# A change to a kernel

A Trainium2 kernel in raw Bass. Each change is traced through the code before it is run; then its result is given, and at the end why.

## The inputs

From the reference program:

~~~python
D_MODEL = 2048
BATCH = 1
SEQ = 512
DEPTH = 1
CHUNK = 64
Q_BLOCK = 128
N_MIXERS = 3
N_HEADS = 4
HEAD_DIM = 256
ATTN_WIDTH = N_HEADS * HEAD_DIM
DIFF_QK_DIM = HEAD_DIM // 2
D_FF = -(-8 * D_MODEL // (3 * 256)) * 256
RMS_EPS = 1e-6
DIFF_EPS = 1e-5
ALIBI_MAX_EXP = 8.0
HI = lax.Precision.HIGHEST
kernel_name = "chunk_causal_hybrid_fox_stickbreak_diffattn"
_drawn_inputs = setup_inputs
def setup_inputs(seed: int = 0) -> dict:
    key = jax.random.key(seed)
    keys = jax.random.split(key, 20)
    D, H, A = D_MODEL, N_HEADS, ATTN_WIDTH
    n_fox = len(range(0, DEPTH, N_MIXERS))
    n_sb = len(range(1, DEPTH, N_MIXERS))
    n_diff = len(range(2, DEPTH, N_MIXERS))
    def nrm(i, shape, scale):
        return jax.random.normal(keys[i], shape, jnp.float32) * scale
    return {
        "x": nrm(0, (BATCH, SEQ, D), 1.0),
        "norm_mix": 1.0 + nrm(1, (DEPTH, D), 0.02),
        "fox_w_in": nrm(2, (n_fox, D, 3 * A + H), D ** -0.5),
        "fox_b_f": 2.0 + nrm(3, (n_fox, H), 0.5),
        "fox_w_out": nrm(4, (n_fox, A, D), A ** -0.5),
        "sb_w_in": nrm(5, (n_sb, D, 3 * A), D ** -0.5),
        "sb_w_out": nrm(6, (n_sb, A, D), A ** -0.5),
        "diff_w_in": nrm(7, (n_diff, D, 3 * A), D ** -0.5),
        "diff_lambda_q1": nrm(8, (n_diff, DIFF_QK_DIM), 0.1),
        "diff_lambda_k1": nrm(9, (n_diff, DIFF_QK_DIM), 0.1),
        "diff_lambda_q2": nrm(10, (n_diff, DIFF_QK_DIM), 0.1),
        "diff_lambda_k2": nrm(11, (n_diff, DIFF_QK_DIM), 0.1),
        "diff_subln": 1.0 + nrm(12, (n_diff, HEAD_DIM), 0.02),
        "diff_w_out": nrm(13, (n_diff, A, D), A ** -0.5),
        "norm_ffn": 1.0 + nrm(14, (DEPTH, D), 0.02),
        "ffn_w_gate_up": nrm(15, (DEPTH, D, 2 * D_FF), D ** -0.5),
        "ffn_w_down": nrm(16, (DEPTH, D_FF, D), D_FF ** -0.5),
        "final_norm": 1.0 + nrm(17, (D,), 0.02),
    }
def setup_inputs(seed=0):
    import zlib
    import numpy as np
    out = dict(_drawn_inputs(seed))
    spreads = {}
    factors = {'norm_mix': 4.331, 'norm_ffn': 4.0, 'final_norm': 2.822}
    for name, (base, spread) in spreads.items():
        noise = np.random.default_rng([zlib.crc32(name.encode()), seed]).standard_normal(out[name].shape)
        drawn = base * np.exp(spread * noise) if base else spread * noise
        out[name] = __import__('jax').numpy.asarray(drawn.astype(out[name].dtype))
    for name, factor in factors.items():
        out[name] = (out[name] * factor).astype(out[name].dtype)
    return out
~~~

## The kernel

This version passes the check below. Parts that the changes do not touch are left out, as marked.

~~~python
from contextlib import ExitStack
import concourse.bass as bass
from concourse import mybir
F32 = mybir.dt.float32
F32R = mybir.dt.float32r
ALU = mybir.AluOpType
ACT = mybir.ActivationFunctionType
AX = mybir.AxisListType.X
P = 128
SLAB = 2048
RAW = 3
RING = 2
BANK = 512
RMS_EPS = 1e-6
FLT_MAX = 3.4028234e38
QK, VV = 4, 2
PER_HEAD = QK + VV
PASSES = ((0, 0), (0, 1), (1, 0))
class At:
    def __init__(self, off, per=0, i=0):
        assert per % (RAW * RING) == 0
        self.off, self.per, self.i = off, per, i
        self.raw, self.ring = off % RAW, off % RING
    def count(self, more=0):
        return self.per * self.i + (self.off + more)
    def landed(self):
        return (16 * (self.per // RAW)) * self.i + 16 * (self.off // RAW + 1)
    def plus(self, j):
        return At(self.off + j, self.per, self.i)
HALF = 256
QK8 = 8
# ... lines 32 to 38 stand in the diff
class Unit:
    def __init__(self, r, u):
        self.r, self.u = r, u
        self.nth = u - PLAIN if r is None else u
        self.first = 8 + 7 * self.nth if r is None else 7 * u
    def part(self, e):
        return counted(G0_PARTS, G_PARTS, self.r, self.first + e + 1)
    def product(self, e):
        return counted(G0_PARTS, G_PARTS, self.r, self.first + e + 1)
    def sums(self, j):
        return counted(2, 8, self.r, 2 * self.nth + j)
    def added_by_dma(self):
        return 16 if self.r is None else 64 * self.r + 16 * (1 + self.nth + 1)
    def combined(self, j):
        return counted(6, 24, self.r, 6 * self.nth + j)
    def copied(self, j):
        return counted(2, 8, self.r, 2 * self.nth + j)
    def taken(self, j):
        return counted(3, 12, self.r, 3 * self.nth + j)
    def silu_before(self):
        return counted(4, 4, self.r, self.u)
    def acts(self):
        return counted(4, 4, self.r, self.u)
    def next(self):
        return Unit(self.r, self.u + 1)
class Down:
    def __init__(self, r, j):
# ... lines 66 to 72 stand in the diff
        return Down(self.r, self.j + 1)
    def count(self, e):
        return counted(SEVENS, SEVENS, self.r, 7 * self.j + e)
    def sums(self, i):
        return counted(4, 4, self.r, 2 * self.j + i)
    def added_by_dma(self):
        return 16 * (self.j + 1) if self.r is None else 32 * self.r + (32 + 16 * (self.j + 1))
    def operands(self, e):
        return counted(7, 7, self.r, e)
    def batch(self):
        return 16 if self.r is None else 16 * self.r + 32
LOADS_0 = {("plain", 0): (2, 1), ("plain", 1): (3, 1), ("plain", 2): (4, 1), ("plain", 3): (5, 1),
           ("plain", 4): (0, 1), ("plain", 5): (1, 1), ("plain", 6): (4, 2), ("plain", 7): (5, 2),
           ("B11", 3): (2, 2), ("B12", 3): (3, 2), ("B22", 3): (4, 3), ("B21", 3): (5, 3)}
SLOT_LOADS_0 = (1, 1, 2, 2, 3, 3)
SLOT_LOADS = (2, 2, 2, 2, 4, 4)
SLOTS = {"B11": (0, 2), "B12": (1, 3), "B22": (4, 4), "B21": (5, 5)}
def fox_layer(nc, x, norm_mix, w_in, b_f, w_out, norm_ffn, w_gu, w_down, norm_out, out):
    _, S, D = x.shape
# ... lines 92 to 94 left out
    F = w_down.shape[1]
# ... lines 96 to 100 left out
    G = 4
    GROUPS = F // P // G
    FFN = 3 * G
    SCALE = HD ** -0.5
    FIRST_WO = PER_HEAD * H
    FIRST_FFN = FIRST_WO + 2 * NC
    SLABS = FIRST_FFN + FFN * GROUPS
    TRI = NT * (NT + 1) // 2 * P
    assert S == BANK and ND * P == SLAB and NC == NT == G == 4 and NH == 2 and GROUPS * G * P == F
    assert FIRST_FFN % RING == 0 and SCALE == 2.0 ** -4
# ... lines 111 to 123 left out
    with ExitStack() as ctx:
# ... lines 125 to 136 left out
        gain_out = placed("gain_out", 56, [P, D])
        scratch = placed("scratch", 104, [P, NT, BANK])
        pack = [placed(f"pack{i}", kb, [P, 1, 8 * HALF]) for i, kb in enumerate((16, 48))]
        down_slot = [placed(f"down_slot{i}", kb, [P, PAIRS, BANK]) for i, kb in enumerate((0, 120, 184, 192, 128, 8))]
        OPERAND_AT = (32, 136, 144, 96, 112, 40, 24)
        operand = [[placed(f"operand{e}_{n}", kb + 4 * part, [P, PAIRS, HALF], F32R) for part, n in enumerate(("hi", "lo"))]
                   for e, kb in enumerate(OPERAND_AT)]
        operand_raw = [placed(f"operand{e}_raw", kb + 4, [P, PAIRS, HALF]) for e, kb in enumerate(OPERAND_AT)]
# ... lines 145 to 191 left out
        pairs = sb("pairs", [P, 2])
# ... lines 193 to 214 left out
        PART_OF = ("B11", "B11", "B11", "B21", "B12", "B22", "B11")
        UNIT_BANKS = ((0, 1, 2, 3), (4, 7, 5, 6))
        def bank_of(at, which):
            return UNIT_BANKS[0 if at.r is None else (at.u + 1) % 2][which]
# ... lines 219 to 223 left out
            return flat(raw)[:, n * PART:(n + 1) * PART]
        third = slot(0)[:, 0:S]
        def ring(r, part, n):
            at = (n + G0_PARTS) % 2 if r is None else n % 2
            return split[part][:, 0, at * PART:(at + 1) * PART]
        def parts(r, more):
            return counted(G0_PARTS, G_PARTS, r, more)
        def place(r, name, i):
            if (name, i) in LOADS_0 and r is None:
                return LOADS_0[name, i]
            n = SLOTS[name][i % 2]
            before = i - G if r is None else i
            return n, (SLOT_LOADS_0[n] if r is None else 0) + (before // 2 if n < 4 else before) + 1
        def wait_loaded(eng, r, name, i):
            n, nth_load = place(r, name, i)
            eng.wait_ge(part_in[n], 16 * nth_load if r is None else (16 * SLOT_LOADS[n]) * r
                        + 16 * (SLOT_LOADS_0[n] + nth_load))
        EIGHTHS = (0, 3, 4, 5, 2, 6, 7)
# ... lines 242 to 248 stand in the diff
            return down_slot[down_place(dn, name)][:, 0:dn.pairs, :].rearrange("p q n -> p (q n)")
        def wait_down_loaded(eng, dn, name):
            n = down_place(dn, name)
            if n < 4:
                eng.wait_ge(down_in[n], dn.batch())
            else:
                eng.wait_ge(down_in[n], dn.added_by_dma())
        def down_ring(dn, part, e):
            return split[part][:, (7 * dn.j + e + 1) % 2, 0:dn.width]
        def down_banks(dn, which):
            first = BANK_PAIRS[(2 * dn.j + which) % 4]
            return ps[:, first:first + 2, :]
        DOWN_SEVEN = ((0, 0, 0, 1), (1, 1, 1, 1), (0, 0, 1, -1), (1, 0, 1, 1), (0, 1, 1, -1), (2, 0, 0, 1), (0, 1, 0, 1))
        def y_pair(dn, e):
            _, half, second, _ = DOWN_SEVEN[e]
            cb = dn.j + 2 * second
            return xres[:, 2 * half:2 * half + 2, cb * BANK:(cb + 1) * BANK]
        def is_last(r):
            return isinstance(r, int) and r == GROUPS - 2
        LAST_UNIT = Unit(GROUPS - 2, G - 1)
        x_in = [sem(f"x_in{i}") for i in range(NT)]
        gain_in = sem("gain_in")
# ... lines 271 to 319 left out
        t_lo = sem("t_lo")
        highs_read = sem("highs_read")
        product = sem("product")
# ... lines 323 to 330 left out
        a_done = sem("a_done")
# ... lines 332 to 380 left out
        def wait_used(eng, at):
# ... lines 382 to 384 left out
            elif n < FIRST_FFN:
                cb, second = divmod(n - FIRST_WO, 2)
                if second:
# ... lines 388 to 395 left out
        def _(sp):
# ... lines 397 to 402 left out
            def load_head(h):
                at = At(0, PER_HEAD, h)
                for j in range(PER_HEAD):
                    a = at.plus(j)
                    col = h * HD + ((j // NH) * A + (j % NH) * P)
                    load(a, tile_of(a, P), w_in_v[:, :, bass.ds(col, P)],
                         first=isinstance(h, int) and j < RAW)
            for tb in range(NT):
                sp.dma_start(xres[:, tb, :], x_v[:, tb, :]).then_inc(x_in[tb], 16)
                if tb == 0:
                    sp.dma_start(gain[:], norm_mix.rearrange("a d -> (a d)").partition_broadcast(P)
                                 ).then_inc(gain_in, 16)
# ... lines 415 to 417 left out
            sp.dma_start(bf_all[:], b_f.rearrange("a h -> (a h)").partition_broadcast(P)).then_inc(bf_in, 16)
            load_head(0)
            with sp.Fori(1, H) as h:
# ... lines 421 to 427 left out
            def load_part(r, name, i):
                n, _ = place(r, name, i)
                if name == "plain":
                    up, second, u = i % 4 >= 2, i % 2, 1 + i // 4
                else:
                    up, second, u = name in ("B12", "B22"), name in ("B21", "B22"), i
                col = u * P + up * F if r is None else (G * P) * r + (G * P + u * P + up * F)
                sp.dma_start(slot(n).rearrange("p (k n) -> p k n", n=P),
                             w_gu_v[:, QK8 * second:QK8 * second + QK8, bass.ds(col, P)]).then_inc(part_in[n], 16)
# ... lines 437 to 439 left out
            def load_after(at):
                more = G - at.u - 1 if is_last(at.r) else 2
                if more > 1:
                    sp.wait_ge(t_lo, at.part(4))
                    load_part(at.r, "B12", at.u + 2)
                if at.r is None:
# ... lines 446 to 450 left out
                if more:
                    sp.wait_ge(t_lo, at.part(5))
                    load_part(at.r, "B22", at.u + 1)
                    sp.wait_ge(t_lo, at.part(6))
                    load_part(at.r, "B21", at.u + 1)
                if more > 1:
                    load_part(at.r, "B11", at.u + 2)
            def load_down(dn, name):
                second = name in ("B21", "B22")
                cb = dn.j + (2 if name in ("B12", "B22") else 0)
                n = down_place(dn, name)
                sp.dma_start(down_slot[n][:, 0:dn.pairs, :],
                             w_down_v[:, bass.ds(dn.first_pair, dn.pairs), int(second), cb * BANK:(cb + 1) * BANK]
                             ).then_inc(down_in[n], 16)
            def load_operand(dn, e):
                sp.dma_start(operand_raw[e][:, 0:dn.pairs, :],
                             a_load[:, bass.ds(dn.first_pair, dn.pairs), EIGHTHS[e], :]).then_inc(operand_in[e], 16)
            def load_after_down(dn):
                last = isinstance(dn.r, int) and dn.r == LAST_BATCH
                more = 1 - dn.j if last else 2
                then = dn.next()
                def operands(*es):
                    if dn.j == 1 and more:
                        for e in es:
                            sp.wait_ge(d_product, dn.count(e) + 1)
                            load_operand(then, e)
                operands(0, 1, 2)
                if more:
                    sp.wait_ge(d_lo, dn.count(4) + 1)
                    load_down(then, "B22")
                if more > 1:
                    load_down(then.next(), "B12")
                operands(3, 4)
                if more:
                    sp.wait_ge(d_lo, dn.count(6) + 1)
                    load_down(then, "B21")
                if more > 1:
                    load_down(then.next(), "B11")
                operands(5, 6)
# ... lines 490 to 493 left out
            for n, name, i in ((1, "B11", 3), (2, "B12", 3), (3, "plain", 6), (4, "plain", 7), (6, "B12", 4),
                               (7, "B22", 3), (8, "B21", 3)):
                sp.wait_ge(t_lo, n)
# ... lines 497 to 500 left out
            sp.wait_ge(t_lo, at.part(4))
            load_part(None, "B12", 5)
            store_pack(0, 0, 4)
            sp.wait_ge(t_lo, at.part(5))
            load_part(None, "B22", 4)
            sp.wait_ge(t_lo, at.part(6))
            load_part(None, "B21", 4)
            load_part(None, "B11", 5)
            with sp.Fori(0, GROUPS - 2) as r:
                for u in range(G):
                    load_after(Unit(r, u))
            for u in range(G):
                load_after(Unit(GROUPS - 2, u))
            at, first, second = LAST_UNIT, Down(None, 0), Down(None, 1)
            for which in range(2):
                sp.wait_ge(stored[which], 16 * (GROUPS - which))
            sp.wait_ge(product, at.product(0))
            load_down(first, "B11")
            load_operand(first, 0)
            sp.wait_ge(product, at.product(1))
            load_down(first, "B12")
            load_operand(first, 1)
            sp.wait_ge(product, at.product(2))
# ... lines 524 to 548 stand in the diff
                    sp.dma_start(out_v[:, tb, q * BANK:(q + 1) * BANK], y(tb, q)).then_inc(out_done, 16)
            sp.wait_ge(out_done, 16 * NT * NC)
        @block.gpsimd
        def _(pool):
            nc.gpsimd.memset(warm, 0.0).then_inc(const_set, 1)
            nc.gpsimd.memset(half[:], -0.5).then_inc(const_set, 1)
            nc.gpsimd.memset(ident[:], 0.0).then_inc(const_set, 1)
            nc.gpsimd.memset(bound[:], FLT_MAX).then_inc(const_set, 1)
            nc.gpsimd.memset(rows[:], 0.0).then_inc(const_set, 1)
            pool.wait_ge(const_set, 5)
            nc.gpsimd.affine_select(out=ident[:], in_=ident[:], compare_op=ALU.not_equal, fill=1.0, base=0,
                                    pattern=[[-1, P]], channel_multiplier=1).then_inc(const_set, 1)
            for part in range(2):
                nc.gpsimd.memset(oT[0][:, part * 4:(part + 1) * 4, :].bitcast(F32), 0.0).then_inc(const_set, 1)
            nc.gpsimd.affine_select(out=bound[:], in_=bound[:], compare_op=ALU.is_ge, fill=-FLT_MAX, base=0,
                                    pattern=[[-1, P]], channel_multiplier=1).then_inc(const_set, 1)
            nc.gpsimd.affine_select(out=rows[:], in_=rows[:], compare_op=ALU.not_equal, fill=1.0, base=0,
                                    pattern=[[-32, H], [-1, 4]], channel_multiplier=1).then_inc(const_set, 1)
            steps = 0
# ... lines 568 to 572 left out
            for norm in range(2):
                for tb in range(NT):
# ... lines 575 to 578 left out
                    else:
                        pool.wait_ge(sq_done, NT + NT * NC * norm - NT + tb + 1)
                        step(nc.gpsimd.tensor_tensor(out=pairs[:], in0=sumsq[:, tb, 0:2], in1=sumsq[:, tb, 2:4],
                                                     op=ALU.add))
                        step(nc.gpsimd.tensor_tensor(out=v1, in0=pairs[:, 0:1], in1=pairs[:, 1:2], op=ALU.add))
# ... lines 584 to 587 left out
                    if tb == 0:
                        pool.wait_ge(gain_in, 16 * (norm + 1))
# ... lines 590 to 594 left out
            def part_by_dma(at, j, into, other, done):
                if at.r is not None or j:
# ... lines 597 to 600 left out
            def unit_sums(at):
                pool.wait_ge(t_sum, at.sums(1))
                wait_loaded(pool, at.r, "B22", at.u)
                part_by_dma(at, 0, "B12", "B22", added3)
                pool.wait_ge(t_lo, at.part(2))
                wait_loaded(pool, at.r, "B21", at.u)
                part_by_dma(at, 1, "B11", "B21", added4)
            unit_sums(Unit(None, PLAIN))
            with pool.Fori(0, GROUPS - 2) as r:
                for u in range(G):
                    unit_sums(Unit(r, u))
            for u in range(G):
                unit_sums(Unit(GROUPS - 2, u))
            pool.wait_ge(part_turns, 2 * (GROUPS * G - PLAIN))
            def add_by_dma(dn, i):
                if dn.r is not None or dn.j or i:
                    pool.wait_ge(turns, counted(4, 4, dn.r, 2 * dn.j + i))
                into, other = (("B12", "B22"), ("B11", "B21"))[i]
                if i:
                    pool.wait_ge(d_lo, dn.count(2) + 1)
                else:
                    pool.wait_ge(d_sum, dn.sums(1))
                wait_down_loaded(pool, dn, other)
                nc.gpsimd.tensor_tensor(out=turn_of[:], in0=half[:], in1=half[:], op=ALU.add).then_inc(turns, 1)
                pool.dma_start(down_part(dn, into), down_part(dn, other), accum_op=ALU.add
                               ).then_inc((d_added3, d_added4)[i], 16)
# ... lines 627 to 636 stand in the diff
                    pool.wait_ge(sq_done, squared(q, tile))
                    block_of = y(2 * half_of + tile, cb)
                    nc.gpsimd.tensor_tensor(out=block_of, in0=block_of, in1=gain_out[:, cb * BANK:(cb + 1) * BANK],
                                            op=ALU.mult).then_inc(weighted, 1)
            def mean_of_three(tb):
                v1 = var[:, tb:tb + 1]
                step(nc.gpsimd.tensor_tensor(out=v1, in0=sumsq[:, tb, 0:1], in1=sumsq[:, tb, 2:3], op=ALU.add))
                step(nc.gpsimd.tensor_tensor(out=v1, in0=v1, in1=sumsq[:, tb, 3:4], op=ALU.add))
                step(nc.gpsimd.tensor_scalar(v1, v1, 1.0 / D, RMS_EPS, ALU.mult, ALU.add))
            last = Down(LAST_BATCH, 0)
            add_by_dma(last, 0)
            add_by_dma(last, 1)
            pool.wait_ge(gain_in, 16 * 3)
            weigh(0)
            weigh(1)
            weigh(2)
            add_by_dma(last.next(), 0)
            weigh(3)
            add_by_dma(last.next(), 1)
# ... lines 656 to 669 left out
        def _(act):
# ... lines 671 to 713 left out
            def head(at, h, before=None):
                fresh = before is None
# ... lines 716 to 770 left out
            with act.Fori(1, H) as h:
# ... lines 772 to 783 left out
            act.dma_start(gain[:], norm_ffn.rearrange("a d -> (a d)").partition_broadcast(P)).then_inc(gain_in, 16)
# ... lines 785 to 814 left out
            def part_hi(r, n, source):
                if r is None and n < 2:
                    wait_used(act, At(FIRST_FFN))
                else:
                    act.wait_ge(highs_read, parts(r, n - 1))
                    act.wait_ge(t_lo, parts(r, n - 1))
# ... lines 821 to 824 left out
            def sum_hi(at, e):
# ... lines 826 to 829 left out
                else:
                    act.wait_ge(t_sum, at.sums(e))
                part_hi(at.r, at.first + e, slot(place(at.r, PART_OF[e], at.u)[0]))
            def copy_first(at):
                act.wait_ge(product, at.product(0))
                if at.r is None:
                    act.wait_ge(a_done, PLAIN)
# ... lines 837 to 840 left out
            def copy_second(at):
                act.wait_ge(product, at.product(1))
                if at.r is not None:
# ... lines 844 to 847 left out
            def take_gate_before(at):
                act.wait_ge(product, at.product(-1))
# ... lines 850 to 853 left out
            def copy_plain(f, source):
                act.wait_ge(a_done, f + 1)
                nc.scalar.activation(pack[f // 2][:, 0, (0, 6 * HALF, 0)[f]:(0, 6 * HALF, 0)[f] + S], source,
                                     ACT.Copy).then_inc(a_copied, 1)
            def unit(at):
                end = is_last(at.r) and at.u == G - 1
                if at.r is not None:
# ... lines 861 to 863 left out
                if at.r is not None:
# ... lines 865 to 868 left out
                plain_hi(at.r, at.first + 3, "B21", at.u)
# ... lines 870 to 872 left out
                act.wait_ge(product, at.product(3))
                act.wait_ge(a_done, at.acts())
# ... lines 875 to 878 left out
                act.wait_ge(product, at.product(5))
                take_left(cc[:, 0:HALF], bank_of(at, 2))
                if end:
                    down_hi(Down(None, 0), 0)
                    split_operand(Down(None, 0), 0)
                else:
                    sum_hi(at.next(), 1)
            def down_hi(dn, e):
                if e in (1, 2):
                    act.wait_ge(d_sum, dn.sums(e))
# ... lines 889 to 894 left out
                if dn.r is None and dn.j == 0 and e < 2:
                    act.wait_ge(product, LAST_UNIT.product((5, 6)[e]))
# ... lines 897 to 900 left out
            def split_operand(dn, e):
                act.wait_ge(operand_in[e], dn.batch())
                nc.scalar.activation(operand[e][0][:, 0:dn.pairs, :], operand_raw[e][:, 0:dn.pairs, :],
                                     ACT.Copy).then_inc(operand_hi, 1)
            def square_y(q):
                half_of, cb = COMPLETE[q]
                dn = Down(LAST_BATCH, q // 4)
# ... lines 908 to 914 left out
            def down(dn):
                last = isinstance(dn.r, int) and dn.r == LAST_BATCH
                end = last and dn.j == 1
                then = dn.next()
                def operands_of(batch, e):
                    if batch is not None:
                        split_operand(batch, e)
                now, later = dn if dn.j == 0 else None, then if dn.j == 1 and not last else None
                down_hi(dn, 2)
                operands_of(now, 5)
                down_hi(dn, 3)
                operands_of(now, 6)
                down_hi(dn, 4)
                operands_of(later, 0)
                down_hi(dn, 5)
                operands_of(later, 1)
                if last:
                    square_y(4 * dn.j)
                down_hi(dn, 6)
                operands_of(later, 2)
                if last:
                    square_y(4 * dn.j + 1)
                if not end:
                    down_hi(then, 0)
                    operands_of(later, 3)
                    if last:
                        square_y(4 * dn.j + 2)
                    down_hi(then, 1)
                    operands_of(later, 4)
                if last and not end:
                    square_y(4 * dn.j + 3)
# ... lines 946 to 971 left out
            act.wait_ge(product, 2)
# ... lines 973 to 975 left out
                fourth_piece(i)
            act.wait_ge(product, 6)
            nc.scalar.activation(third, ps[:, GU[0][0], :], ACT.Silu).then_inc(silu_done, 1)
            plain_hi(None, 8, "B11", 3)
            sum_hi(Unit(None, 3), 1)
            act.wait_ge(product, 8)
            copy_plain(0, ga[:])
            copy_plain(1, cc[:])
            unit(Unit(None, PLAIN))
            with act.Fori(0, GROUPS - 2) as r:
                for u in range(G):
                    unit(Unit(r, u))
            for u in range(G):
                unit(Unit(GROUPS - 2, u))
            first = Down(None, 0)
            split_operand(first, 1)
            take_gate_before(LAST_UNIT.next())
            gate_before(LAST_UNIT.next())
# ... lines 994 to 1007 stand in the diff
            square_y(7)
            finish(2)
            finish(3)
        @block.vector
        def _(dve):
            def split_lo(at):
                dve.wait_ge(hi_ready, at.count(1))
                nc.vector.tensor_tensor(split[1][:, at.ring, :], raw[:, at.raw, :],
                                        f32(split[0][:, at.ring, :]), ALU.subtract).then_inc(lo_ready, 1)
            def take_hT(norm, tb):
                for q in range(4):
                    n = 4 * NT * norm + 4 * tb + q
                    dve.wait_ge(hT_hi, n + 1)
                    nc.vector.tensor_tensor(turned_to(1, norm, tb, q),
                                            ps[:, turned(norm, tb, q)[0], :].rearrange("p (c t) -> p c t", t=P),
                                            f32(turned_to(0, norm, tb, q)),
                                            ALU.subtract).then_inc(hT_done, 1)
            def normalise(norm, tb):
                dve.wait_ge(rstd_ready, NT * norm + tb + 1)
                if tb == 0:
                    dve.wait_ge(gain_in, 16 * (norm + 1))
# ... lines 1029 to 1070 left out
            def head(at, h, head_col, before=None):
                fresh = before is None
# ... lines 1073 to 1142 left out
            with dve.Fori(1, H) as h:
# ... lines 1144 to 1176 left out
            def finish(tb):
                dve.wait_ge(rstd_ready, NT * 2 + tb + 1)
                dve.wait_ge(gain_in, 16 * 3)
                nc.vector.scalar_tensor_tensor(y(tb, 1), y(tb, 1), rstd[:, tb:tb + 1], gain_out[:, BANK:2 * BANK],
# ... lines 1181 to 1184 left out
            def part_lo(r, n, source):
                dve.wait_ge(t_hi, parts(r, n + 1))
                if r is None and n < 2:
                    wait_used(dve, At(FIRST_FFN))
                else:
                    dve.wait_ge(product, parts(r, n - 1))
                nc.vector.tensor_tensor(ring(r, 1, n), source, f32(ring(r, 0, n)), ALU.subtract).then_inc(t_lo, 1)
# ... lines 1192 to 1198 left out
            def first_sum(at):
                dve.wait_ge(t_lo, at.part(0))
                wait_loaded(dve, at.r, "B12", at.u)
                sum_of(at, "B11", "B12")
            def second_sum(at):
                dve.wait_ge(t_lo, at.part(1))
# ... lines 1205 to 1213 left out
                dve.wait_ge(x_taken, at.taken(0))
                add_right(ga[:, HALF:S], bank_before(at))
            def plain_out(f, into):
                dve.wait_ge(silu_done, f + 1)
                if f:
                    dve.wait_ge(product, 4 * f)
                else:
                    wait_used(dve, At(FIRST_FFN + 1))
                nc.vector.tensor_tensor(into, ps[:, GU[f % 2][1], :], into, ALU.mult).then_inc(a_done, 1)
            def eighth(which, i):
                return pack[which][:, 0, i * HALF:(i + 1) * HALF]
            def packed(which, out, in0, in1, op):
                nc.vector.tensor_tensor(eighth(which, out), eighth(which, in0), eighth(which, in1),
                                        op).then_inc(pack_step, 1)
            def first_of_pair(which, steps):
                packed(which, 2, 0, 1, ALU.subtract)
            def second_of_pair(which, steps):
                packed(which, 3, 1, 7, ALU.subtract)
                dve.wait_ge(pack_step, steps + 2)
# ... lines 1233 to 1239 stand in the diff
                if not odd:
                    dve.wait_ge(stored[which], 16 * at.r + 16)
# ... lines 1242 to 1247 stand in the diff
                else:
                    first_of_pair(which, 0)
            def unit(at):
                end = is_last(at.r) and at.u == G - 1
                unit_lo(at, 1)
                second_sum(at)
                if at.r is not None:
                    gate_right_before(at)
                    unit_lo(at, 2)
                    act_before(at)
                else:
                    plain_out(2, third)
                    dve.wait_ge(a_copied, 2)
                    first_of_pair(0, 0)
                    second_of_pair(0, 0)
                    unit_lo(at, 2)
                unit_lo(at, 3)
                if at.r is None:
                    dve.wait_ge(a_copied, 3)
                    first_of_pair(1, 4)
                dve.wait_ge(product, at.product(2))
# ... lines 1269 to 1274 left out
                dve.wait_ge(product, at.product(4))
                combine(qq[:], qq[:], bank(at, 0), ALU.subtract)
                unit_lo(at, 6)
                dve.wait_ge(a_done, at.acts())
                dve.wait_ge(combined, at.combined(3))
                combine(cc[:, HALF:S], qq[:, 0:HALF], qq[:, HALF:S], ALU.add)
                if not end:
                    unit_lo(at.next(), 0)
                    first_sum(at.next())
                dve.wait_ge(x_taken, at.taken(2))
                add_right(cc[:, 0:HALF], bank_of(at, 2))
                if end:
                    down_lo(Down(None, 0), 0)
                    operand_low(Down(None, 0), 0)
            def down_lo(dn, e):
                dve.wait_ge(d_hi, dn.count(e) + 1)
                if dn.r is None and dn.j == 0 and e < 2:
                    dve.wait_ge(product, LAST_UNIT.product((5, 6)[e]))
# ... lines 1293 to 1302 left out
            def operand_low(dn, e):
                dve.wait_ge(operand_hi, dn.operands(e) + 1)
                nc.vector.tensor_tensor(operand[e][1][:, 0:dn.pairs, :], operand_raw[e][:, 0:dn.pairs, :],
                                        f32(operand[e][0][:, 0:dn.pairs, :]), ALU.subtract).then_inc(operand_lo, 1)
# ... lines 1307 to 1314 left out
            def down(dn):
                last = isinstance(dn.r, int) and dn.r == LAST_BATCH
                end = last and dn.j == 1
                then = dn.next()
                def operands_of(batch, e):
                    if batch is not None:
                        operand_low(batch, e)
                now, later = dn if dn.j == 0 else None, then if dn.j == 1 and not last else None
                down_lo(dn, 1)
                operands_of(now, 4)
                down_sum(dn, 1)
                add_y(dn, 0)
                down_lo(dn, 2)
                operands_of(now, 5)
                add_y(dn, 1)
                down_lo(dn, 3)
                operands_of(now, 6)
                add_y(dn, 2)
                down_lo(dn, 4)
                operands_of(later, 0)
                add_y(dn, 3)
                down_lo(dn, 5)
                operands_of(later, 1)
                add_y(dn, 4)
                down_lo(dn, 6)
                operands_of(later, 2)
                add_y(dn, 5)
                if not end:
                    down_lo(then, 0)
                    down_sum(then, 0)
                    operands_of(later, 3)
                    add_y(dn, 6)
# ... lines 1347 to 1391 left out
            sum_piece(2)
            named_lo(None, 2, "plain", 2)
            sum_piece(3, between=lambda: named_lo(None, 3, "plain", 3))
            third_low(3)
            plain_out(0, ga[:])
            for i in range(4):
                fourth_piece(i)
                named_lo(None, 4 + i, "plain", 4 + i)
                fourth_low(i)
            plain_out(1, cc[:])
            unit_lo(Unit(None, 3), 0)
            first_sum(Unit(None, 3))
            unit(Unit(None, PLAIN))
            with dve.Fori(0, GROUPS - 2) as r:
                for u in range(G):
                    unit(Unit(r, u))
            for u in range(G):
                unit(Unit(GROUPS - 2, u))
            first = Down(None, 0)
# ... lines 1411 to 1426 stand in the diff
            finish(1)
            add_y(last, 6, slice(1, 2))
            finish(2)
            finish(3)
        @block.tensor
        def _(pe):
            def products(bank, stationary, moving, tiles, first=True, last=True):
                for t in tiles:
                    for sp, mp in PASSES:
                        ins = nc.tensor.matmul(bank, stationary(sp, t), moving(mp, t),
                                               start=first and t == tiles[0] and (sp, mp) == PASSES[0],
                                               stop=last and t == tiles[-1] and (sp, mp) == PASSES[-1])
                return ins
            def turn(norm, tb):
                for q in range(4):
                    bank, used = turned(norm, tb, q)
                    wait_normalised(pe, norm, tb, q)
                    if used:
                        pe.wait_ge(hT_done, used)
# ... lines 1446 to 1495 left out
            def head(at, h, before=None):
                fresh = before is None
# ... lines 1498 to 1541 left out
            with pe.Fori(1, H) as h:
# ... lines 1543 to 1592 left out
            def plain_part(n, bank, second):
# ... lines 1594 to 1596 left out
                if n == 6:
                    pe.wait_ge(a_done, 1)
                out = ps[:, bank, :].rearrange("p (h t) -> p h t", t=HALF)
                for k in range(QK8):
                    for part in range(2):
                        ins = nc.tensor.matmul(out, ring(None, 0, n)[:, k * P:(k + 1) * P], h_ffn[part][:, :, QK8 * second + k, :],
                                               start=second == 0 and k == 0 and part == 0, stop=False)
                ins.then_inc(highs_read, 1)
                pe.wait_ge(t_lo, n + 1)
                for k in range(QK8):
                    ins = nc.tensor.matmul(out, ring(None, 1, n)[:, k * P:(k + 1) * P], h_ffn[0][:, :, QK8 * second + k, :],
                                           start=False, stop=second == 1 and k == QK8 - 1)
                ins.then_inc(product, 1)
            def half_product(at, e):
# ... lines 1611 to 1619 left out
                pe.wait_ge(t_lo, at.part(e))
# ... lines 1621 to 1624 left out
                ins.then_inc(product, 1)
            def unit(at):
                first = at.r is None
# ... lines 1628 to 1632 left out
                if first:
                    pe.wait_ge(a_done, 2)
# ... lines 1635 to 1646 left out
            def down_product(dn, e, by_tile=False):
                which = DOWN_SEVEN[e][0]
                banks = down_banks(dn, which)
                fresh = e in (0, 1, 5)
                if dn.j == 0:
                    pe.wait_ge(operand_lo, dn.operands(e) + 1)
                pe.wait_ge(d_hi, dn.count(e) + 1)
                if e == 5 and dn.r is None and dn.j == 0:
                    pe.wait_ge(a_done, GROUPS * G)
                if dn.r is not None or dn.j or e > 1:
                    pe.wait_ge(y_added, dn.count((-1, 0, 1, 2, 3, 0, 5)[e]))
                def passes(part_of_t, parts_of_s, tiles, ends):
                    for i in range(dn.pairs):
                        for tile in tiles:
                            for part in parts_of_s:
                                ins = nc.tensor.matmul(
                                    banks[:, tile, :], operand[e][part][:, i, tile * P:(tile + 1) * P],
                                    down_ring(dn, part_of_t, e)[:, i * BANK:(i + 1) * BANK],
                                    start=fresh and not part_of_t and i == 0 and part == 0,
                                    stop=ends and i == dn.pairs - 1, skip_group_check=True)
                    return ins
                if by_tile:
                    pe.wait_ge(d_lo, dn.count(e) + 1)
                    for tile in range(2):
                        passes(0, range(2), [tile], False)
                        passes(1, range(1), [tile], True).then_inc(d_product, 1)
                    return
                passes(0, range(2), range(2), False).then_inc(d_highs, 1)
                pe.wait_ge(d_lo, dn.count(e) + 1)
                passes(1, range(1), range(2), True).then_inc(d_product, 1)
            at = At(FIRST_FFN)
            pe.wait_ge(hT_done, 4 * NT + 4 * (NT // 2))
            early(at, GU[0][0], 0)
            early(at.plus(1), GU[0][1], 0, range(0, ND // 2))
            turn(1, 3)
            early(at.plus(1), GU[0][1], 0, range(ND // 2, ND))
            pe.wait_ge(hT_done, 4 * NT * 2)
            early(at, GU[0][0], 1).then_inc(slab_used, 1)
            early(at.plus(1), GU[0][1], 1).then_inc(slab_used, 1)
            for n in range(8):
                plain_part(n, GU[(n // 4 + 1) % 2][n // 2 % 2], n % 2)
            unit(Unit(None, PLAIN))
            with pe.Fori(0, GROUPS - 2) as r:
                for u in range(G):
                    unit(Unit(r, u))
            for u in range(G):
                unit(Unit(GROUPS - 2, u))
# ... lines 1694 to 1703 stand in the diff
_INS = ["x", "norm_mix", "fox_w_in", "fox_b_f", "fox_w_out", "norm_ffn", "ffn_w_gate_up", "ffn_w_down", "final_norm"]
def kernel(**inputs):
    import numpy as _np
    import concourse.bacc as _bacc
    from concourse import mybir as _mybir
    from concourse.bass_utils import run_bass_kernel_spmd as _run
    nc = _bacc.Bacc("TRN2", target_bir_lowering=False, num_devices=1)
    arrays, args = {}, []
    for name in _INS:
        a = _np.ascontiguousarray(inputs[name])
        arrays[f"in_{name}_dram"] = a
        args.append(nc.dram_tensor(f"in_{name}_dram", a.shape, _mybir.dt.from_np(a.dtype), kind="ExternalInput").ap())
    shape = tuple(inputs["x"].shape)
    args.append(nc.dram_tensor("out_0_dram", shape, _mybir.dt.float32, kind="ExternalOutput").ap())
    fox_layer(nc, *args)
    r = _run(nc, [arrays], core_ids=[0])
    return r.results[0]["out_0_dram"]
~~~

## The check

Each version is built for the chip and then run in the instruction-level simulator with its race detector on. The run must end, and the outputs must be finite and agree with the reference within bounds. A version can fail by a data race, a semaphore race, a deadlock, NaN or inf, wrong values, a read of memory that it has not written, or a refusal by the build. The simulator fills memory that was never written with NaN and refuses most reads of bytes that still belong to an earlier tile.

## Change 1, to the kernel above

~~~diff
--- before.py
+++ after.py
@@ -32,7 +32,8 @@
 PART = 1024
 PLAIN = 3
 G0_PARTS, G_PARTS = 15, 28
-PAIRS_0, PAIRS = 2, 4
+PAIRS_0, PAIRS, PAIRS_LAST = 3, 4, 3
+LAST_BATCH = 4
 SEVENS = 14
 def counted(first, per, r, more):
     return more if r is None else per * r + (first + more)
@@ -66,7 +67,7 @@
         if j == 2:
             r, j = 0 if r is None else r + 1, 0
         self.r, self.j = r, j
-        self.pairs = PAIRS_0 if r is None else PAIRS
+        self.pairs = PAIRS_0 if r is None else PAIRS_LAST if isinstance(r, int) and r == LAST_BATCH else PAIRS
         self.width = self.pairs * BANK
         self.first_pair = 0 if r is None else PAIRS * r + PAIRS_0
     def next(self):
@@ -242,7 +243,7 @@
         DOWN_SLOTS = {"B11": (0, 2), "B12": (1, 3), "B22": (4, 4), "B21": (5, 5)}
         DOWN_OF = ("B11", "B11", "B11", "B22", "B12", "B21", "B11")
         BANK_PAIRS = (4, 6, 0, 2)
-        LAST_BATCH = (GROUPS * G // 2 - PAIRS_0) // PAIRS - 1
+        assert PAIRS_0 + PAIRS * LAST_BATCH + PAIRS_LAST == GROUPS * G // 2
         def down_place(dn, name):
             return DOWN_SLOTS[name][dn.j]
         def down_part(dn, name):
@@ -524,25 +525,25 @@
             load_down(first, "B22")
             load_operand(first, 2)
             load_operand(first, 3)
-            sp.wait_ge(product, at.product(4))
+            sp.wait_ge(product, at.product(3))
+            load_down(first, "B21")
+            sp.wait_ge(t_lo, at.part(6))
+            load_operand(first, 4)
+            load_operand(first, 5)
+            sp.wait_ge(product, at.product(6))
+            load_operand(first, 6)
             load_down(second, "B11")
             load_down(second, "B12")
-            sp.wait_ge(product, at.product(5))
-            load_down(first, "B21")
-            load_operand(first, 5)
-            sp.wait_ge(t_lo, at.part(6))
-            load_operand(first, 4)
-            sp.wait_ge(product, at.product(6))
-            load_operand(first, 6)
+            load_after_down(first)
             store_pack(GROUPS * G // 2 - 1, 1, 4 * (GROUPS * G // 2))
+            load_after_down(second)
             sp.wait_ge(stored[1], 16 * GROUPS)
-            load_after_down(first)
-            load_after_down(second)
-            with sp.Fori(0, LAST_BATCH) as r:
+            with sp.Fori(0, LAST_BATCH - 1) as r:
                 for j in range(2):
                     load_after_down(Down(r, j))
-            for j in range(2):
-                load_after_down(Down(LAST_BATCH, j))
+            for r in (LAST_BATCH - 1, LAST_BATCH):
+                for j in range(2):
+                    load_after_down(Down(r, j))
             for tb in range(NT):
                 for q, ready, count in ((2, out_act, 1), (1, out_dve, 1), (0, out_dve, 2), (3, out_act, 2)):
                     sp.wait_ge(ready, 2 * tb + count)
@@ -627,10 +628,13 @@
             for j in range(2):
                 for i in range(2):
                     add_by_dma(Down(None, j), i)
-            with pool.Fori(0, LAST_BATCH) as r:
+            with pool.Fori(0, LAST_BATCH - 1) as r:
                 for j in range(2):
                     for i in range(2):
                         add_by_dma(Down(r, j), i)
+            for j in range(2):
+                for i in range(2):
+                    add_by_dma(Down(LAST_BATCH - 1, j), i)
             def weigh(q):
                 half_of, cb = COMPLETE[q]
                 for tile in range(2):
@@ -994,14 +998,15 @@
             down_hi(first, 1)
             for e in range(2, 5):
                 split_operand(first, e)
-            act.dma_start(gain_out[:], norm_out.partition_broadcast(P)).then_inc(gain_in, 16)
             for j in range(2):
                 down(Down(None, j))
-            with act.Fori(0, LAST_BATCH) as r:
+            with act.Fori(0, LAST_BATCH - 1) as r:
                 for j in range(2):
                     down(Down(r, j))
-            for j in range(2):
-                down(Down(LAST_BATCH, j))
+            act.dma_start(gain_out[:], norm_out.partition_broadcast(P)).then_inc(gain_in, 16)
+            for r in (LAST_BATCH - 1, LAST_BATCH):
+                for j in range(2):
+                    down(Down(r, j))
             square_y(6)
             finish(0)
             finish(1)
@@ -1233,7 +1238,7 @@
                 packed(which, 4, 3, 0, ALU.subtract)
                 dve.wait_ge(pack_step, steps + 3)
                 packed(which, 5, 4, 6, ALU.add)
-            def act_before(at):
+            def act_before(at, sums=True):
                 which = ((at.u - 1) % G) // 2
                 odd = at.u % 2 == 0
                 at_pair = 6 * HALF if odd else 0
@@ -1242,6 +1247,8 @@
                 dve.wait_ge(silu_done, at.silu_before())
                 nc.vector.tensor_tensor(pack[which][:, 0, at_pair:at_pair + S], ga[:], cc[:],
                                         ALU.mult).then_inc(a_done, 1)
+                if not sums:
+                    return
                 dve.wait_ge(a_done, at.acts())
                 if odd:
                     second_of_pair(which, 8 * at.r + (4 if at.u == 0 else 8 if at.u == 2 else 12))
@@ -1411,16 +1418,18 @@
             down_sum(first, 0)
             operand_low(first, 1)
             gate_right_before(LAST_UNIT.next())
-            act_before(LAST_UNIT.next())
+            act_before(LAST_UNIT.next(), sums=False)
             for e in range(2, 4):
                 operand_low(first, e)
-            for j in range(2):
-                down(Down(None, j))
-            with dve.Fori(0, LAST_BATCH) as r:
+            down(first)
+            second_of_pair(1, 4 * (GROUPS * G // 2) - 3)
+            down(Down(None, 1))
+            with dve.Fori(0, LAST_BATCH - 1) as r:
                 for j in range(2):
                     down(Down(r, j))
-            for j in range(2):
-                down(Down(LAST_BATCH, j))
+            for r in (LAST_BATCH - 1, LAST_BATCH):
+                for j in range(2):
+                    down(Down(r, j))
             last = Down(LAST_BATCH, 1)
             finish(0)
             add_y(last, 6, slice(0, 1))
@@ -1694,10 +1703,13 @@
             for j in range(2):
                 for e in range(7):
                     down_product(Down(None, j), e)
-            with pe.Fori(0, LAST_BATCH) as r:
+            with pe.Fori(0, LAST_BATCH - 1) as r:
                 for j in range(2):
                     for e in range(7):
                         down_product(Down(r, j), e)
+            for j in range(2):
+                for e in range(7):
+                    down_product(Down(LAST_BATCH - 1, j), e)
             for j in range(2):
                 for e in range(7):
                     down_product(Down(LAST_BATCH, j), e, by_tile=j == 1 and e == 6)
~~~

### Trace

1. The diff, hunk by hunk:
 - Constants: `PAIRS_0` goes 2 -> 3, `PAIRS_LAST = 3`, `LAST_BATCH = 4`.
 - `Down.__init__`: 3 pairs for the first batch and for integer batch 4, otherwise 4.
 - `LAST_BATCH` formula replaced by an assert.
 - sync: order and waits of the first loads into `down_slot` and `operand_raw` change. `load_after_down(first)` moves before the last `store_pack`, and batch 3 is peeled.
 - gpsimd: batch 3 is peeled.
 - scalar: the `gain_out` load moves after the loop, and batch 3 is peeled.
 - vector, `act_before`: new `sums` flag that returns before the pair sums.
 - vector, tail: `act_before(..., sums=False)`, then `down(first)`, then `second_of_pair(1, 4 * (GROUPS * G // 2) - 3)` on `pack[1]` and `pack_step`. Batch 3 is peeled.
 - tensor: batch 3 is peeled.

2. Sizes. D_FF = ceil(16384/768)*256 = 22*256 = 5632, so F/P = 44, GROUPS = 11 and there are 22 pairs. The assert gives 3 + 4*4 + 3 = 22 and holds. `first_pair` is 0 for the first batch, then 3, 7, 11, 15, 19. Batch 4 covers pairs 19..21, in bounds. The old formula gave (22-2)//4-1 = 4, so batch numbers do not change.

3. Do the peeled batches see the right width? In a loop r reaches 2, and `then` from Down(r,1) is batch 3, four pairs; `then.next()` is also batch 3. The integer pass r = 3 builds Down(4,0) with integer 4, so three pairs. The symbolic test `isinstance(r, int)` is never needed for batch 4. Counts such as 14*3 + ... are the ones the loop would give. Closed.

4. The first batch's ring is wider: 1536 columns instead of 1024. For e = 1, `down_ring` takes row (0+1+1)%2 = 0 of `split`, columns 0..1535. The unit ring lives in row 0: LAST_UNIT has first = 21, so e = 5 is n = 26 at columns 0..1023, and e = 6 is n = 27 at 1024..2047. The new width reaches n = 27's bytes. `LAST_UNIT.product((5, 6)[e])` makes down e = 1 wait for product 6 on both scalar and vector, so both halves are already read. For e = 0 the row is 1, outside the unit ring.

5. Slots and operands. A `down_slot` holds 4*512*4 = 8 KiB and 6 KiB are used; an operand part holds 4 KiB and 3 KiB are used. The visible ranges (`down_slot` at 0, 120, 184, 192, 128, 8; operands at 32, 136, 144, 96, 112, 40, 24; packs at 16 and 48; `gain_out` at 56) do not overlap. What previously lived under them, such as h_ffn pieces and unit slots, is in left-out lines. So the earlier "B21" load after product(3), and operand 5 after t_lo part 6 (which itself implies only product(4)), cannot be decided.

6. The DRAM read of activations. The first batch reads pairs 0..2, and the waits are `stored[0] >= 176` and `stored[1] >= 160`, that is, all but pair 21. `load_after_down(second)` reads batch 0, pairs 3..6. Pair 21 is read only for batch 4, after `sp.wait_ge(stored[1], 16 * GROUPS)`. The order is kept.

7. Now the vector tail. `packed` increments `pack_step` by 1. `first_of_pair` gives one increment. `second_of_pair` gives one, waits `steps + 2`, gives another, waits `steps + 3`, gives the third. So a pair makes 4 increments, and `steps` must be the count before the whole pair, `first_of_pair` included.
 Test at the start: Unit(None,3) calls `first_of_pair(0, 0)` (count 1), then `second_of_pair(0, 0)`: count 2, wait 2, count 3, wait 3, count 4. Then `first_of_pair(1, 4)`: count 5.
 Unit(0,0): `which` = 1, steps 8*0+4 = 4: count 6, wait 6, count 7, wait 7, count 8. Unit(0,1) gives 9. Unit(0,2) has steps 8: count 10, wait 10, up to 12. Unit(0,3) gives 13.
 Each group adds 8, so before Unit(r,0) the count is 5 + 8r. A middle trip, r = 5, u = 0: count 45, steps 44, wait 46 after one increment. Tight again.

8. The last pair. Groups r = 0..9 run (GROUPS-2 = 9 is the last), so after Unit(9,3), whose `first_of_pair(1, 0)` opens pair 21, the count is 5 + 80 = 85. Before the change, `act_before(LAST_UNIT.next())` had at.u = 4 and at.r = 9, which gives steps 72+12 = 84. That waited for 86 with the count at 86.

9. What does the new call pass? 4 * 22 - 3 = 85. `packed(1, 3, 1, 7)` takes the count to 86. Then `dve.wait_ge(pack_step, steps + 2)` asks for 87. The increment that would make 87 is `packed(which, 4, 3, 0, ...)`, which stands behind this wait on the same engine.
 Could anything else raise `pack_step`? The waits of step 7 match the printed increments exactly, and `store_pack(..., 4 * (GROUPS * G // 2))` carries 88 = 85 + 3, the whole total. The visible `sums=False` path returns before any sum, so it adds none. No increment is left over to supply 87. The vector stream stops here for ever.

10. Is this point reached? `down(first)` precedes it. From sync it needs operands 4..6 and the first-batch slots, loaded before `load_after_down(first)`, and, for `down_lo(then, 0)` and `down_sum(then, 0)`, the second "B11" and "B12", also loaded before that. Sync's `load_after_down(first)` waits only on d_lo counts 5 and 7, which `down(first)` produces before the stuck wait. No earlier cycle shows. Afterwards sync sits in the last `store_pack` wanting 88, while scalar, tensor and gpsimd run out of vector increments.

11. Remaining places. `gain_out` is loaded on scalar before batches 3 and 4, and its readers wait `gain_in` at 48. `act_before(..., sums=False)` still does the multiply and the a_done increment, so a_done reaches 44 for `pe.wait_ge(a_done, GROUPS * G)`. The last pair's sums lose their direct `a_done` wait in `act_before`, but `down(first)` lies between and the tensor engine waits a_done there. This is secondary.

12. Weighing. The undecided early loads in step 5 could be a race, but no printed line shows one. The off-by-one base, 85 instead of 84, stops the vector engine on every schedule. The forecast is a hang at the `pack_step` wait in the last `second_of_pair`.

Verdict before the run: it deadlocks (chance of passing: 3 in 100).

### Result

The version deadlocked.

~~~text
DeadlockException: Deadlock detected!
simulate(): machine quiescent with 19 timeline(s) still parked — deadlock:
  Core 0: DVE waits for an instruction of its own.
  The program has branches, so an instruction said to be still to come may never run.
  Core 0: DVE is stuck at I-3562 (TensorTensor, kernel.py:1231): pack_step (Sem174) is 86 and must be >= 87. DVE I-3562 (TensorTensor, kernel.py:1231) would add 1, but DVE is stuck at it; 1 more instruction would add to it.
  Core 0: PL is stuck at I-832 (EventSemaphore, just before kernel.py:625): d_lo (Sem201) is 8 and must be >= 10. DVE I-3567 (T
~~~

## Trying a fix

Step 9 found this fault. DVE is stuck at I-3562 (kernel.py:1231) with pack_step 86 where 87 is asked, the base 85 plus 2. The base must exclude all four of the pair's increments, so `- 3` has to become `- 4`, giving 84.

~~~diff
--- before.py
+++ after.py
@@ -1423,5 +1423,5 @@
                 operand_low(first, e)
             down(first)
-            second_of_pair(1, 4 * (GROUPS * G // 2) - 3)
+            second_of_pair(1, 4 * (GROUPS * G // 2) - 4)
             down(Down(None, 1))
             with dve.Fori(0, LAST_BATCH - 1) as r:
~~~

With base 84 the waits ask for 86 and 87, each supplied by the subtraction just before it, and the total reaches the 88 that the last `store_pack` names. The patch adds no new wait. The risk is a fault hidden so far: the earlier operand and "B21" loads over memory of left-out tiles, or the dropped `a_done` wait, which the tensor engine's wait before `down_product` 5 likely covers through `add_y`. A pass is likely. Chance of passing: 87 in 100.

The patched version passed the check.

The run confirms the base of 84 and that `sums=False` without a direct `a_done` wait raises no race in the check; it was not run on a chip. It does not show what orders the last product before the pair sums, since the body of `add_y` is left out. The patch cures the fault, adds no wait and gives up nothing of the change. No printed line shows another place to mend.

## Why change 1 failed

In `second_of_pair` the argument `steps` is the `pack_step` count before the whole pair, so a pair's opening increment from `first_of_pair` does not belong in it. Before the change `act_before` took the base from the unit, `8 * at.r + 12`, which left that increment out; the total minus three put it in. A chip would hang too: the code leaves the wait unsatisfiable, and the Trainium skill's page "Debugging Trainium Hangs" lists unsatisfiable semaphore waits as a cause.

The trace in hindsight. The forecast of the trace was right. Steps 7 to 9 decided it, and they hold. Step 10's claim that `down(first)` completes is borne out: the vector engine reached the call behind it, and `d_lo` at 8 is seven plus `down_lo(then, 0)`. Step 5 left the earlier "B21" and operand loads open on left-out lines; the patched version keeps them, so the check found no race there. Step 11 called the missing direct `a_done` wait secondary; the patched version passes without it, so the check did not need it, though the cover rests partly on the unprinted body of `add_y`. Sync's stop in the last `store_pack` also leans on an unprinted body, and the shown part of the message does not reach it.

To carry over. When a deferred call takes an absolute semaphore base, recompute that base from all earlier increments and compare it with the value the old call passed, minding whether the half already issued is counted in it. Also list the waits that an early return skips.
